# A change to a kernel

A Trainium2 kernel in Tile. Each change is traced through the code before it is run; then its result is given, and at the end why.

## The inputs

From the reference program:

~~~python
D_MODEL = 1024
BATCH = 1
SEQ = 512
DEPTH = 1
CTX_LEN = 256
GRID_W = 64
D_FOURIER = D_MODEL // 2
FOURIER_GROUPS = 4
FOURIER_GROUP_DIM = D_FOURIER // FOURIER_GROUPS
D_REC = D_MODEL - D_FOURIER
REC_HEADS = 4
REC_HEAD_DIM = D_REC // REC_HEADS
CHUNK = 64
SUB_CHUNK = 16
N_EXPERTS = 16
EC_CAPACITY_FACTOR = 2
D_EXPERT = 2816
NORM_EPS = 1e-6
D_IN = D_FOURIER + 5 * D_REC
N_ADA = 6
kernel_name = "hybrid_fnet_hgrn2_ec_moe_dit"
_drawn_inputs = setup_inputs
def setup_inputs(seed: int = 0) -> dict:
    key = jax.random.key(seed)
    ks = jax.random.split(key, 20)
    nrm = lambda k, shape, s: jax.random.normal(k, shape, jnp.float32) * s
    D = D_MODEL
    return {
        "x": nrm(ks[0], (BATCH, SEQ, D), 1.0),
        "c": nrm(ks[1], (BATCH, D), 1.0),
        "ctx": nrm(ks[2], (BATCH, CTX_LEN, D), 1.0),
        "c_ctx": nrm(ks[3], (D,), 1.0),
        "w_ada": nrm(ks[4], (DEPTH, D, N_ADA * D), 0.5 * D ** -0.5),
        "b_ada": nrm(ks[5], (DEPTH, N_ADA * D), 0.01),
        "g_mix": 1.0 + nrm(ks[6], (DEPTH, D), 0.02),
        "w_in": nrm(ks[7], (DEPTH, D, D_IN), D ** -0.5),
        "w_fourier": nrm(ks[8], (DEPTH, FOURIER_GROUPS, FOURIER_GROUP_DIM, FOURIER_GROUP_DIM), FOURIER_GROUP_DIM ** -0.5),
        "lb_logits": nrm(ks[9], (DEPTH + 1, 2, D_REC), 0.5),
        "g_rec": 1.0 + nrm(ks[10], (DEPTH, D_REC), 0.02),
        "w_out": nrm(ks[11], (DEPTH, D, D), D ** -0.5),
        "g_ffn": 1.0 + nrm(ks[12], (DEPTH, D), 0.02),
        "w_router": nrm(ks[13], (DEPTH, D, N_EXPERTS), D ** -0.5),
        "w_exp_gate": nrm(ks[14], (DEPTH, N_EXPERTS, D, D_EXPERT), D ** -0.5),
        "w_exp_up": nrm(ks[15], (DEPTH, N_EXPERTS, D, D_EXPERT), D ** -0.5),
        "w_exp_down": nrm(ks[16], (DEPTH, N_EXPERTS, D_EXPERT, D), D_EXPERT ** -0.5),
        "g_final": 1.0 + nrm(ks[17], (D,), 0.02),
    }
def setup_inputs(seed=0):
    import zlib
    import numpy as np
    out = dict(_drawn_inputs(seed))
    spreads = {}
    factors = {'ctx': 8.0,
     'c_ctx': 8.0,
     'b_ada': 5.599,
     'g_mix': 8.0,
     'lb_logits': 8.0,
     'g_rec': 8.0,
     'g_ffn': 8.0,
     'g_final': 2.871}
    for name, (base, spread) in spreads.items():
        noise = np.random.default_rng([zlib.crc32(name.encode()), seed]).standard_normal(out[name].shape)
        drawn = base * np.exp(spread * noise) if base else spread * noise
        out[name] = __import__('jax').numpy.asarray(drawn.astype(out[name].dtype))
    for name, factor in factors.items():
        out[name] = (out[name] * factor).astype(out[name].dtype)
    return out
~~~

## The kernel

This version passes the check below. Parts that the changes do not touch are left out, as marked.

~~~python
from contextlib import ExitStack
import numpy as np
import concourse.bass as bass
from concourse import mybir
from concourse._compat import with_exitstack
from concourse.masks import make_identity
F32 = mybir.dt.float32
F32R = mybir.dt.float32r
BF16 = mybir.dt.bfloat16
I32 = mybir.dt.int32
AF = mybir.ActivationFunctionType
ALU = mybir.AluOpType
AX = mybir.AxisListType
PSUM = bass.MemoryType.PSUM
P = 128
S = 512
CT = 256
D = 1024
NK = D // P
NH = 4
NE = 16
CAP = 64
DE = 2816
HALF = DE // 2
EPS = 1e-6
NROW = HALF // P
NSLOT_L = 7
NSLOT_R = 6
ADA_AT = (1, 4)
ADA_END = 5
TURN_AT = (6, 7)
WARM = (44, 0, 4, 0, 0)
TURN = 3.0
TURN1 = 1.3
INIT_AT = 4
CTXF = 3
C_COND = 0
C_BADA = 16
C_GMIX = 64
C_GFFN = 72
C_GREC = 80
C_GFIN = 84
C_VEC = 92
C_WR = 0
C_WF = 128
C_LB = 640
C_MAT = 656
K_CC = 0
K_SC = 128
K_MASK = 256
K_IOTA = 448
K_TRI = 512
K_ALL = 640
NPOS = S // 2 + 1
NEV = S // 4 + 1
def raw(ap, offset, dims):
    return bass.AP(ap.tensor, ap.offset + offset, [list(ap.ap[0])] + [list(d) for d in dims])
@with_exitstack
def hybrid_kernel(ctx: ExitStack, tc, x, ctxt, small, const, pos, w_ada, b_ada, w_in, w_out,
                  wg, wu, wd, out):
    nc = tc.nc
    nv, ns, ng, nt = nc.vector, nc.scalar, nc.gpsimd, nc.tensor
    ALL = slice(None)
    EN = mybir.EngineType
    front = ExitStack()
    ps = ctx.enter_context(tc.tile_pool(name="ps", bufs=1, space=PSUM))
    NB = {"acc": 4, "c": 2, "m": 1, "z": 1}
    def bank(tag, name):
        return ps.tile([P, 512], F32, tag=tag, bufs=NB[tag], name=name)
    pz = ctx.enter_context(tc.tile_pool(name="pz", bufs=1, side="left"))
    pk = tc.alloc_tile_pool(name="pk", bufs=1, side="left")
    p1b = tc.alloc_tile_pool(name="p1b", bufs=1, side="left")
    wst = tc.alloc_tile_pool(name="wst", bufs=1, side="right")
    hl = tc.alloc_tile_pool(name="hl", bufs=1, side="right")
    pc = tc.alloc_tile_pool(name="pc", bufs=1, side="left")
    sm = hl.tile([P, C_VEC], F32, name="sm")
    ns.dma_start(sm, small[:, :C_VEC])
    smm = hl.tile([P, C_MAT], F32, name="smm")
    cst = hl.tile([P, K_ALL], F32, name="cst")
    ident = pz.tile([P, P], F32, name="ident")
    make_identity(nc, ident)
    ones = pz.tile([P, 32], F32, name="ones")
    ng.memset(ones, 1.0)
    mhalf = pz.tile([P, 8], F32, name="mhalf")
    ng.memset(mhalf, -0.5)
    gt2b = pz.tile([P, 512], F32, name="gt2b")
    mask = cst[:, K_MASK:K_MASK + 192].rearrange("p (l t) -> p l t", l=6).bitcast(I32)
    one = ones[:, 0:1]
    def rms_scale(r_out, ss, n, width):
        nv.tensor_scalar(r_out, ss, 1.0 / width, EPS, op0=ALU.mult, op1=ALU.add)
        ng.tensor_tensor(r_out, r_out, mhalf[:, :n], op=ALU.pow)
    xlat = pk.tile([P, 4, D], F32, tag="rows", name="xlat")
    xctx = p1b.tile([P, 2, D], F32, tag="u", name="xctx")
    RB, SB = 4, 4
    def raw_tile(name):
        return wst.tile([P, 2, 512], F32, tag="raw", bufs=RB, name=name)
    def load_seg(col, kk, name):
        w = raw_tile(name)
        nc.sync.dma_start(w, w_in[kk * 256:(kk + 1) * 256, col:col + 512]
                          .rearrange("(a p) f -> p a f", p=P))
        return w
    def split_tile(w, name, low=None):
        wh = wst.tile([P, 2, 512], F32R, tag="wh", bufs=SB, name=f"{name}h")
        wl = wst.tile([P, 2, 512], F32R, tag="wl", bufs=SB, name=f"{name}l")
        ns.copy(wh, w)
        (low or nv).tensor_tensor(wl, w, wh.bitcast(F32), op=ALU.subtract)
        return wh, wl
    def mm3(o, a, b, start, stop):
        nt.matmul(o, lhsT=a[0], rhs=b[0], start=start, stop=False)
        nt.matmul(o, lhsT=a[1], rhs=b[0], start=False, stop=False)
        nt.matmul(o, lhsT=a[0], rhs=b[1], start=False, stop=stop)
    def pick(pair, sl):
        return (pair[0][sl], pair[1][sl])
    for i in range(4):
        nc.sync.dma_start(xlat[:, i, :], x[i * P:(i + 1) * P])
    cs = hl.tile([P, NK, 32], F32, name="cs")
    ng.memset(cs, 0.0)
    cond = sm[:, C_COND:C_COND + 16].rearrange("p (k r) -> p k r", r=2)
    csig = pz.tile([P, NK, 2], F32, name="csig")
    ns.activation(csig, cond, AF.Sigmoid)
    nv.tensor_tensor(cs[:, :, :2], cond, csig, op=ALU.mult)
    bada = sm[:, C_BADA:C_BADA + 48]
    def ada_mm(acc, k, j, w, n):
        nt.matmul(acc[32 * j:32 * j + 32, :n], lhsT=cs[:, k, :], rhs=w,
                  start=(k == 0), stop=(k == NK - 1), tile_position=(0, 32 * j))
    a1 = pz.tile([P, 2, NK], F32, name="a1")
    sh1 = pz.tile([P, 2, NK], F32, name="sh1")
    class AdaFirst:
        def __init__(self, n):
            self.n = n
            if n % 2 == 0:
                w = p1b.tile([P, 2, 4, 256], F32, tag="v", name=f"adaw{n}_v")
                self.w = [w[:, 0], w[:, 1]] + [pc.tile([P, 4, 256], F32, tag=f"fctx{d}", name=f"adaw{n}_{d}")
                                               for d in range(2)]
            else:
                self.w = [wst.tile([P, 4, 256], F32, tag="wh" if t % 2 else "wl", bufs=SB, name=f"adaw{n}_{t}")
                          for t in range(4)]
            for t, w in enumerate(self.w):
                k4, a = divmod(t, 2)
                c0 = a * D + n * 256
                nc.sync.dma_start(w, w_ada[k4 * 512:(k4 + 1) * 512, c0:c0 + 256].rearrange("(b p) d -> p b d", p=P))
        def part(self, t):
            if t == 0:
                self.acc = bank("m" if self.n == 0 else "z", f"adaA{self.n}")
            for b in range(4):
                for j in range(4):
                    ada_mm(self.acc, 4 * t + b, j, self.w[2 * t + j // 2][:, b, (j % 2) * P:(j % 2 + 1) * P], P)
        def finish(self):
            n = self.n
            hs = slice(2 * n, 2 * n + 2)
            row = pc.tile([P, P], F32, tag="gcc", bufs=2, name=f"adar{n}")
            nv.tensor_copy(row, self.acc[:, :P])
            tp = bank("m", f"adaT{n}")
            nt.transpose(tp[:, :P], row, ident)
            src = raw(tp[:], 0, [[1, 2], [32, 4]])
            t = pc.tile([P, 2, 2], F32, tag="adat", bufs=2, name=f"adat{n}")
            nv.tensor_tensor(t, src[:, :, 2:4], bada[:, 8 + 2 * n:10 + 2 * n][:, None].to_broadcast([P, 2, 2]),
                             op=ALU.add)
            nv.scalar_tensor_tensor(a1[:, :, hs], t, 1.0,
                                    sm[:, C_GMIX:C_GMIX + 8][:, None, hs].to_broadcast([P, 2, 2]),
                                    op0=ALU.add, op1=ALU.mult)
            nv.tensor_tensor(sh1[:, :, hs], src[:, :, 0:2], bada[:, hs][:, None].to_broadcast([P, 2, 2]),
                             op=ALU.add)
    fq = p1b.tile([P, NH, 3, S], F32, tag="fq", name="xT_")
    xT = fq.rearrange("p h a s -> p (h a s)").rearrange("p (k n) -> p k n", n=S + CT)
    ssq = pz.tile([P, 6], F32, name="ssq")
    rr = pz.tile([P, 6], F32, name="rr")
    def norm_rows(i, rows):
        junk = p1b.tile([P, D], F32, tag="gg", name=f"junk{i}")
        ns.activation(junk, rows, AF.Square, accum_out=ssq[:, i:i + 1])
        rms_scale(rr[:, i:i + 1], ssq[:, i:i + 1], 1, D)
        nv.tensor_scalar(rows, rows, rr[:, i:i + 1], None, op0=ALU.mult)
    def turn_lat(tp, k, i):
        nt.transpose(tp[:, i * P:(i + 1) * P], xlat[:, i, k * P:(k + 1) * P], ident)
    def evict_lat(tp, k):
        (ns.copy if k % 2 else nv.tensor_copy)(xT[:, k, :S], tp)
    def turn_ctx(k):
        tp = bank("c", f"xTc{k}")
        for a in range(2):
            for i in range(2):
                nt.transpose(tp[:, (2 * a + i) * P:(2 * a + i + 1) * P],
                             xctx[:, i, (k + a) * P:(k + a + 1) * P], ident)
        (ns.copy if k % 4 else nv.tensor_copy)(xT[:, k:k + 2, S:], tp.rearrange("p (a n) -> p a n", a=2))
    hlA = hl.tile([P, 2, 4, S], F32R, name="hlA")
    hl2 = tc.alloc_tile_pool(name="hl2", bufs=1, side="right")
    hlB = hl2.tile([P, 2, 4, S], F32R, name="hlB")
    def lat(k, sl=ALL):
        t = hlB if k < 4 else hlA
        return (t[:, 0, k % 4, sl], t[:, 1, k % 4, sl])
    hctx = (pc.tile([P, NK, CT], F32R, name="hctx_h"), pc.tile([P, NK, CT], F32R, name="hctx_l"))
    mods = pc.tile([P, 4, S], F32, tag="adaacc", name="mods")
    def modulate(k, r, between=None):
        src = xT[:, k, :S] if r == 0 else xT[:, k, S:]
        hi, lo = lat(k) if r == 0 else pick(hctx, (ALL, k))
        ns.activation(hi, src, AF.Identity, bias=sh1[:, r, k:k + 1], scale=a1[:, r, k:k + 1])
        m = mods[:, k % 4, :S if r == 0 else CT]
        nv.tensor_scalar(m, src, a1[:, r, k:k + 1], sh1[:, r, k:k + 1], op0=ALU.mult, op1=ALU.add)
        if between:
            between()
        nv.tensor_tensor(lo, m, hi.bitcast(F32), op=ALU.subtract)
    class Segment:
        def __init__(self, name, col, rows, with_ctx, low=None):
            self.name, self.col, self.rows, self.with_ctx = name, col, rows, with_ctx
            self.al, self.low = None, low
            self.loaded = {}
            self.parts = {}
            self.ahead, self.follow = False, None
        def split(self, kk, a, high=None, low=None):
            if kk not in self.loaded:
                self.load(kk)
            if a == 0:
                self.parts[kk] = [wst.tile([P, 2, 512], F32R, tag=t, bufs=SB, name=f"{self.name}{kk}{t}")
                                  for t in ("wh", "wl")]
            w, (wh, wl) = self.loaded[kk], self.parts[kk]
            (high or ns.copy)(wh[:, a], w[:, a])
            if low:
                low.tensor_tensor(wl[:, a], w[:, a], wh[:, a].bitcast(F32), op=ALU.subtract)
                return
            ng.tensor_tensor(wl[:, a], w[:, a], wh[:, a].bitcast(F32), op=ALU.subtract)
        def load(self, kk):
            self.loaded[kk] = load_seg(self.col, kk, f"{self.name}{kk}r")
        def units(self, kk):
            if self.al is None:
                self.al = [bank("acc", f"{self.name}_l{i}") for i in range(4)]
                self.ac = [bank("c", f"{self.name}_c{i}") for i in range(2)] if self.with_ctx else []
            if kk in self.parts:
                w2 = self.parts.pop(kk)
            else:
                if kk not in self.loaded:
                    self.load(kk)
                w2 = split_tile(self.loaded.pop(kk), f"{self.name}{kk}", self.low)
            for a in range(2):
                k = 2 * kk + a
                if self.ahead and kk + 1 < 4:
                    self.split(kk + 1, a)
                elif self.ahead and self.follow:
                    self.follow.split(0, a)
                st, sp = k == 0, k == NK - 1
                w = pick(w2, (ALL, a))
                for i in range(4):
                    cb = slice(i * P, (i + 1) * P)
                    if self.rows:
                        mm3(self.al[i], lat(k, cb), w, st, sp)
                    else:
                        mm3(self.al[i], pick(w, (ALL, cb)), lat(k), st, sp)
                    yield
                if self.with_ctx and self.rows:
                    for i in range(2):
                        mm3(self.ac[i], pick(hctx, (ALL, k, slice(i * P, (i + 1) * P))), w, st, sp)
                        yield
                elif self.with_ctx:
                    for i in range(4):
                        cb = slice(i * P, (i + 1) * P)
                        mm3(self.ac[i // 2][:, (i % 2) * CT:(i % 2 + 1) * CT],
                            pick(w, (ALL, cb)), pick(hctx, (ALL, k)),
                            st and i % 2 == 0, sp and i % 2 == 1)
                        if i % 2:
                            yield
        def step(self, kk):
            for _ in self.units(kk):
                pass
    class AdaGroup:
        def __init__(self, g):
            self.g, self.acc = g, None
        def step(self, k):
            g = self.g
            if self.acc is None:
                self.acc = pc.tile([P, 2, D], F32, tag="adaacc", name=f"adaacc{g}")
            w = (adabuf[0][:, 0:2], adabuf[0][:, 2:4], adabuf[1])[k % 3]
            nc.sync.dma_start(w, w_ada[k * P:(k + 1) * P, g * 2048:(g + 1) * 2048]
                              .rearrange("p (a d) -> p a d", a=2))
            for a in range(2):
                if k == 0:
                    nv.tensor_scalar(self.acc[:, a], w[:, a], cs[:, k, :1], None, op0=ALU.mult)
                else:
                    nv.scalar_tensor_tensor(self.acc[:, a], w[:, a], cs[:, k, :1], self.acc[:, a],
                                            op0=ALU.mult, op1=ALU.add)
        def finish(self):
            g = self.g
            brow = pc.tile([P, 512], F32, tag="gcc", bufs=2, name=f"brow{g}")
            ng.memset(brow, 0.0)
            for j in range(4):
                c0 = g * 2048 + j * 512
                ng.dma_start(brow[32 * j:32 * j + 1, :], b_ada[:, c0:c0 + 512])
            row = pc.tile([P, 512], F32, tag="gcc", bufs=2, name=f"adag{g}")
            acc = bank("z", f"ada{g}")
            for j in range(4):
                nt.matmul(acc[32 * j:32 * j + 32], lhsT=ones, rhs=self.acc[:, j // 2, (j % 2) * 512:(j % 2 + 1) * 512],
                          start=True, stop=True, tile_position=(0, 32 * j))
            nv.tensor_tensor(row, acc, brow, op=ALU.add)
            tp = bank("m", f"adagT{g}")
            for i in range(4):
                nt.transpose(tp[:, i * P:(i + 1) * P], row[:, i * P:(i + 1) * P], ident)
            return row, raw(tp[:], 0, [[32, 4], [P, 4]])
    sq = Segment("q", 512, False, False)
    sff = Segment("ff", 1536, False, True)
    sfb = Segment("fb", 2048, False, True)
    sv = Segment("v", 1024, True, True)
    sg = Segment("g", 2560, False, False, ng)
    su = Segment("u", 0, False, False, ng)
    opening = ExitStack()
    opening.enter_context(tc.manual_schedule(engines={EN.PE, EN.DVE, EN.Activation, EN.Pool, EN.SP}))
    idle = bank("z", "idle")
    def active(n):
        for _ in range(n):
            nt.transpose(idle[:, :P], ident, ident)
    active(WARM[0])
    ada = AdaFirst(0)
    for kk in range(2):
        sq.load(kk)
    tps = [bank("acc", f"xTp{k}") for k in range(4)]
    for i in range(4):
        norm_rows(i, xlat[:, i, :])
        for k in range(4):
            turn_lat(tps[k], k, i)
        active(WARM[1 + i])
        if i == 2:
            ada.part(0)
    for k in range(4):
        evict_lat(tps[k], k)
    ada.part(1)
    ada.finish()
    turned = {}
    for n in range(4):
        for k in (2 * n, 2 * n + 1):
            if n == 0:
                modulate(k, 0, lambda: sq.split(0, k, nv.tensor_copy, nv if k == 0 else ng))
            else:
                modulate(k, 0)
        for k in turned:
            evict_lat(turned[k], k)
        turned = {}
        if n < 3:
            ada = AdaFirst(n + 1)
            if n < 2:
                sq.load(n + 2)
        if n == 2:
            for i in range(2):
                nc.sync.dma_start(xctx[:, i, :], ctxt[i * P:(i + 1) * P])
            nc.sync.dma_start(smm, small[:, C_VEC:])
            nc.sync.dma_start(cst, const)
        for m, _ in enumerate(sq.units(n)):
            if n < 3 and m < 2:
                sq.split(n + 1, m)
            if n < 3 and m in ADA_AT:
                ada.part(ADA_AT.index(m))
            if n < 2 and m in TURN_AT:
                k = 4 + 2 * n + TURN_AT.index(m)
                turned[k] = bank("c", f"xTp{k}")
                for i in range(4):
                    turn_lat(turned[k], k, i)
            if n < 3 and m == ADA_END:
                ada.finish()
            if n == 3 and m == 0:
                for i in range(2):
                    norm_rows(4 + i, xctx[:, i, :])
    for k in range(0, NK, 2):
        turn_ctx(k)
    opening.close()
    lbl = smm[:, C_LB:C_LB + 16].rearrange("p (l q) -> p l q", l=2)
    lb = pz.tile([P, 2, NH], F32, name="lb")
    omlb = pz.tile([P, 2, NH], F32, name="omlb")
    lbt = pz.tile([P, 2, 8], F32, name="lbt")
    lbm = pz.tile([P, 8], F32, name="lbm")
    nv.tensor_tensor(lbm, lbl[:, 0, :], lbl[:, 1, :], op=ALU.max)
    nv.tensor_tensor(lbt, lbl, lbm[:, None, :].to_broadcast([P, 2, 8]), op=ALU.subtract)
    ns.activation(lbt, lbt, AF.Exp)
    nv.tensor_tensor(lbm, lbt[:, 0, :], lbt[:, 1, :], op=ALU.add)
    nv.reciprocal(lbm, lbm)
    nv.tensor_tensor(lb.rearrange("p a h -> p (a h)"), lbt[:, 0, :], lbm, op=ALU.mult)
    nv.tensor_scalar(omlb, lb, -1.0, 1.0, op0=ALU.mult, op1=ALU.add)
    for k in range(NK):
        modulate(k, 1)
    fq = p1b.tile([P, NH, 3, S], F32, tag="fq", name="fq")
    for i in range(NH):
        ns.activation(fq[:, i, 2, :], sq.al[i], AF.Sigmoid)
        nv.tensor_tensor(fq[:, i, 2, :], sq.al[i], fq[:, i, 2, :], op=ALU.mult)
    v_all = p1b.tile([P, 4, 512], F32, tag="v", name="v")
    v_lat = [v_all[:, i] for i in range(4)]
    s0 = p1b.tile([P, 2, NH, P], F32, name="s0")
    v_ctx = [pc.tile([P, 512], F32, name=f"vc{i}") for i in range(2)]
    fctx = [pc.tile([P, NH, CT], F32, tag=f"fctx{d}", name=f"fctx{d}") for d in range(2)]
    def gates_ctx(d, seg):
        for b in range(2):
            hs = slice(2 * b, 2 * b + 2)
            ns.activation(fctx[d][:, hs, :], seg.ac[b].rearrange("p (h n) -> p h n", h=2), AF.Sigmoid)
            for i in (2 * b, 2 * b + 1):
                nv.tensor_scalar(fctx[d][:, i, :], fctx[d][:, i, :], omlb[:, d, i:i + 1],
                                 lb[:, d, i:i + 1], op0=ALU.mult, op1=ALU.add)
    def gates_lat(d, seg, i):
        ns.activation(fq[:, i, d, :], seg.al[i], AF.Sigmoid)
        nv.tensor_scalar(fq[:, i, d, :], fq[:, i, d, :], omlb[:, d, i:i + 1], lb[:, d, i:i + 1],
                         op0=ALU.mult, op1=ALU.add)
    zero = pc.tile([P, CT], F32, name="zero")
    ng.memset(zero, 0.0)
    def ctx_states(d):
        gs = []
        for b in range(2):
            g = pc.tile([P, 2, CT], F32, tag="gcc", bufs=2, name=f"gcc{d}_{b}")
            ng.memset(g[:, :, CT - 1:CT] if d == 0 else g[:, :, 0:1], 1.0)
            for a in range(2):
                f = fctx[d][:, 2 * b + a, :]
                o, i_ = (g[:, a, CT - 2::-1], f[:, CT - 1:0:-1]) if d == 0 else (g[:, a, 1:], f[:, :CT - 1])
                nv.tensor_tensor_scan(o, i_, zero[:, :CT - 1], 1.0, ALU.mult, ALU.add)
            nv.scalar_tensor_tensor(g, fctx[d][:, 2 * b:2 * b + 2, :], -1.0, g, op0=ALU.add, op1=ALU.mult)
            gs.append(g)
        yield
        for b in range(2):
            tp = bank("m", f"kcT{d}_{b}")
            for a in range(2):
                for n in range(2):
                    nt.transpose(tp[:, (2 * a + n) * P:(2 * a + n + 1) * P], gs[b][:, a, n * P:(n + 1) * P], ident)
            kt = pc.tile([P, 4, P], F32, tag="kct", name=f"kct{d}_{b}")
            ns.copy(kt.rearrange("p a b -> p (a b)"), tp)
            yield
            so = bank("z", f"s0p{d}_{b}")
            for a in range(2):
                h = 2 * b + a
                for n in range(2):
                    nt.matmul(so[:, a * P:(a + 1) * P], lhsT=kt[:, 2 * a + n, :],
                              rhs=v_ctx[n][:, h * P:(h + 1) * P], start=(n == 0), stop=(n == 1))
            ns.activation(s0[:, d, 2 * b:2 * b + 2, :], so[:, :2 * P].rearrange("p (a e) -> p a e", a=2),
                          AF.Copy, scale=-1.0)
            yield
    adabuf = (pk.tile([P, 4, D], F32, tag="rows", name="adabuf0"),
              p1b.tile([P, 2, D], F32, tag="gg", name="adabuf1"))
    ag1, ag2 = AdaGroup(1), AdaGroup(2)
    for kk in range(4):
        sv.step(kk)
        ag1.step(2 * kk)
        ag1.step(2 * kk + 1)
    for i in range(4):
        ns.copy(v_lat[i], sv.al[i])
    for i in range(2):
        ns.copy(v_ctx[i], sv.ac[i])
    gt1b = hl.tile([P, D], F32, name="gt1b")
    arow1, atp = ag1.finish()
    sh2 = pz.tile([P, NK], F32, name="sh2")
    nv.tensor_copy(sh2.rearrange("p (j i) -> p j i", j=2), atp[:, 2:4, :])
    for j in range(2):
        src = arow1[32 * j:32 * j + 1, :]
        ns.dma_start(gt1b[:, j * 512:(j + 1) * 512],
                     bass.AP(src.tensor, src.offset, [list(src.ap[0]), [0, P], [1, 512]]))
    for kk in range(4):
        sff.step(kk)
        ag2.step(2 * kk)
        ag2.step(2 * kk + 1)
    gates_ctx(0, sff)
    for i in range(NH):
        gates_lat(0, sff, i)
    arow2, atp = ag2.finish()
    a2 = pz.tile([P, NK], F32, name="a2")
    nv.scalar_tensor_tensor(a2.rearrange("p (j i) -> p j i", j=2), atp[:, 0:2, :], 1.0,
                            sm[:, C_GFFN:C_GFFN + 8].rearrange("p (j i) -> p j i", j=2),
                            op0=ALU.add, op1=ALU.mult)
    for j in range(2):
        src = arow2[64 + 32 * j:65 + 32 * j, :]
        ns.dma_start(gt2b[64 * j:64 * j + 64, :],
                     bass.AP(src.tensor, src.offset, [list(src.ap[0]), [0, 64], [1, 512]]))
    cst0 = ctx_states(0)
    next(cst0)
    for kk in range(4):
        for n, _ in enumerate(sfb.units(kk)):
            if kk > 0 and n % 8 == 4:
                next(cst0, None)
    for _ in cst0:
        pass
    for i in range(2):
        gates_lat(1, sfb, i)
    gates_ctx(1, sfb)
    for i in range(2, NH):
        gates_lat(1, sfb, i)
    class Filler:
        def __init__(self):
            self.q = []
            self.due = []
            self.new = []
        def add(self, name, gen):
            self.q.append((name, gen))
        def post(self, fn):
            self.new.append(fn)
        def flush(self):
            for fn in self.due:
                fn()
            self.due, self.new = self.new, []
        def take(self, n):
            c = 0.0
            while n > 0 and self.q:
                try:
                    c = next(self.q[0][1]) or 0.65
# ... lines 491 to 498 left out
        def until(self, name):
            while any(nm == name for nm, _ in self.q):
                self.take(1)
    sg.ahead = su.ahead = True
    sg.follow = su
    for a in range(2):
        sg.split(0, a)
    gg = p1b.tile([P, NH, S], F32, tag="gg", name="gg")
    front.enter_context(tc.manual_schedule(engines={EN.PE, EN.DVE, EN.Activation, EN.Pool}))
    fill = Filler()
    early = pz.tile([P, 1], F32, name="early")
    ns.activation(early, fq[:, NH - 1, 1, :1], AF.Silu)
    def gate_out(i):
        ns.activation(gg[:, i, :], sg.al[i], AF.Silu)
    def g_units():
        for kk in range(4):
            for n, _ in enumerate(sg.units(kk)):
                if kk == 3 and n >= 4:
                    fill.post(lambda i=n - 4: gate_out(i))
                yield
# ... lines 519 to 522 left out
    ph = tc.alloc_tile_pool(name="ph", bufs=1, side="left", reuse_waits="tile")
    mr = pk.tile([P, 2, NH, S], F32R, tag="rows", name="mr")
    mrh = [mr[:, 0, h, :] for h in range(NH)]
    mrl = [mr[:, 1, h, :] for h in range(NH)]
    HEADS = {}
    INIT = {}
    def head_init(h):
        f, q = fq[:, h, 0:2, :], fq[:, h, 2, :]
        X = ph.tile([P, 4, S], F32, tag="X", bufs=2, name=f"X{h}")
        kms = {}
        def merge(B, g):
            if g == 0:
                kms[B] = ph.tile([P, S], F32, tag="km", bufs=2, name=f"km{h}_{B}")
            ns.copy(kms[B].rearrange("p (n g b) -> p n g b", g=2, b=B)[:, :, g, :],
                    X[:, 3 * g, :].rearrange("p (n g b) -> p n g b", g=2, b=B)[:, :, g, :])
        ks = ph.tile([P, S], F32, tag="ks", bufs=1, name=f"ks{h}")
        Ts = [f]
        n = S // 2
        while n >= 4:
            Ts.append(ph.tile([P, 2, n], F32, tag=f"T{S // n}", bufs=1 if n >= S // 8 else 2, name=f"T{h}_{S // n}"))
            n //= 2
        def decay(i):
            v = Ts[i].rearrange("p s (n g) -> p s n g", g=2)
            (ng if i < 3 else nv).tensor_tensor(Ts[i + 1], v[:, :, :, 0], v[:, :, :, 1], op=ALU.mult)
        nv.tensor_tensor(X[:, 1, :], f[:, 1, :], q, op=ALU.mult)
        ns.activation(X[:, 0, :], f[:, 0, :], AF.Identity, bias=one, scale=-1.0)
# ... lines 549 to 560 left out
    def head_scores(h):
        X, ks, kms, merge, Ts, decay = INIT.pop(h)
        f, q = fq[:, h, 0:2, :], fq[:, h, 2, :]
        at = ph.tile([P, 4, P], F32, tag="at", bufs=2, name=f"at{h}")
        dg = ph.tile([P, 4, 32], F32, tag="dg", bufs=2, name=f"dg{h}")
        def quads(l, kf, qf):
            b = bank("c", f"sc{h}_{l}")
            for c in range(4):
                for qd in range(4):
                    t0 = c * P + qd * 32
                    nt.matmul(b[32 * qd:32 * qd + 32, 32 * c:32 * c + 32],
                              lhsT=kf(t0), rhs=qf(t0), start=True, stop=True,
                              tile_position=(0, 32 * qd))
            return b[:, :P].rearrange("p (c t) -> p c t", c=4)
        def take_scores(l, sc):
            if l == 1:
                ns.copy(dg, sc)
            else:
                nv.copy_predicated(dg, mask[:, l][:, None, :].to_broadcast([P, 4, 32]), sc)
        B = 1
        l = 1
        while B < P:
# ... lines 583 to 588 left out
            else:
                sc = bank("c", f"sc{h}_b{B}")
                nq = P // B
                for c in range(4):
                    for qd in range(nq):
# ... lines 594 to 596 left out
                        nt.matmul(sc[B * qd:B * qd + B, B * c:B * c + B],
                                  lhsT=X[:, ksl, t0:t0 + B], rhs=X[:, qsl, tq:tq + B],
                                  start=True, stop=True, tile_position=(0, B * qd))
            n = S // (2 * B)
            XA = X[:, 0:2, :].rearrange("p s (n g b) -> p s n g b", g=2, b=B)[:, :, :, 0, :]
            XB = X[:, 2:4, :].rearrange("p s (n g b) -> p s n g b", g=2, b=B)[:, :, :, 1, :]
# ... lines 603 to 628 left out
    def head_out(h):
        X, T, at = HEADS.pop(h)
        hc = slice(h * P, (h + 1) * P)
        st = ph.tile([P, 2, 3, P], F32, tag="st", name=f"st{h}")
        order = ((0, 1, 2), (3, 2, 1))
        kts = []
        def turn_keys(d):
            tp = bank("mz"[d], f"ktp{h}_{d}")
            for i, c in enumerate(order[d]):
                nt.transpose(tp[:, i * P:(i + 1) * P], X[:, 3 * d, c * P:(c + 1) * P], ident)
            kt = ph.tile([P, 3, P], F32, tag="kt", bufs=2, name=f"kt{h}_{d}")
            kts.append(kt)
            fill.post(lambda: ns.copy(kt.rearrange("p a b -> p (a b)"), tp[:, :384]))
        def states(d):
            dp = bank("mz"[d], f"dS{h}_{d}")
            for i, c in enumerate(order[d]):
                nt.matmul(dp[:, i * P:(i + 1) * P], lhsT=kts[d][:, i, :], rhs=v_lat[c][:, hc],
                          start=True, stop=True)
            def update():
                for i, c in enumerate(order[d]):
                    prev = s0[:, d, h, :] if i == 0 else st[:, d, i - 1, :]
                    nv.scalar_tensor_tensor(st[:, d, i, :], prev, T[:, d, c:c + 1],
                                            dp[:, i * P:(i + 1) * P], op0=ALU.mult, op1=ALU.add)
            fill.post(update)
# ... lines 653 to 659 left out
        for c in range(4):
# ... lines 661 to 663 left out
            sb = s0[:, 1, h, :] if c == 3 else st[:, 1, 2 - c, :]
            nt.matmul(oc, lhsT=at[:, c, :], rhs=v_lat[c][:, hc], start=True, stop=False)
            nt.matmul(oc, lhsT=X[:, 2, tk], rhs=sf, start=False, stop=False)
            nt.matmul(oc, lhsT=X[:, 1, tk], rhs=sb, start=False, stop=True)
            if c == 1:
                yield
        y = ph.tile([P, 4, P], F32, tag="y", name=f"y{h}")
        ss = ph.tile([P, 4], F32, tag="oss", name=f"oss{h}")
        rh = ph.tile([P, 4], F32, tag="orr", name=f"orr{h}")
        tmp = ph.tile([P, S], F32, tag="ytmp", name=f"ytmp{h}")
        def squares():
            for c in range(4):
                ns.activation(y[:, c, :], op[:, c * P:(c + 1) * P], AF.Square, accum_out=ss[:, c:c + 1])
        def scaled():
            for c in range(4):
                ns.activation(y[:, c, :], op[:, c * P:(c + 1) * P], AF.Copy, scale=rh[:, c:c + 1])
        def gated():
            nv.scalar_tensor_tensor(tmp, op, sm[:, C_GREC + h:C_GREC + h + 1], gg[:, h, :],
                                    op0=ALU.mult, op1=ALU.mult)
# ... lines 683 to 692 left out
        yield
        (nv if h == NH - 1 else ng).tensor_tensor(mrl[h], tmp, mrh[h].bitcast(F32), op=ALU.subtract)
        yield
    raws, wos = {}, {}
    def load_out(k):
        raws[k] = raw_tile(f"wo{k}r")
        nc.sync.dma_start(raws[k].rearrange("p a f -> p (a f)"), w_out[k * P:(k + 1) * P, :])
    def gate_cols(k, a, eng):
        eng.tensor_tensor(raws[k][:, a], raws[k][:, a], gt1b[:, a * 512:(a + 1) * 512], op=ALU.mult)
    def split_high(k, a):
        if a == 0:
            wos[k] = [wst.tile([P, 2, 512], F32R, tag=t, bufs=SB, name=f"wo{k}{t}") for t in ("wh", "wl")]
        ns.copy(wos[k][0][:, a], raws[k][:, a])
    def split_low(k, a, eng):
        wh, wl = wos[k]
        eng.tensor_tensor(wl[:, a], raws[k][:, a], wh[:, a].bitcast(F32), op=ALU.subtract)
# ... lines 709 to 711 left out
    def out_mm(i, k, hf):
        mm3(oacc[i][hf], pick(mix[k], (ALL, slice(i * P, (i + 1) * P))), pick(wos[k], (ALL, hf)),
            k == 0, k == NK - 1)
    FT = {}
    H = S // 2
    def after_u():
        u_sb = p1b.tile([P, NH, S], F32, tag="u", name="u_sb")
        def wo_step(k, n):
            if n in (0, 2):
                gate_cols(k, n // 2, nv if k < 3 else ng)
            elif n in (3, 5):
                split_high(k, n // 4)
            elif n in (4, 6):
                split_low(k, n // 6, ng)
        for kk in range(4):
            for n, _ in enumerate(su.units(kk)):
                if kk == 3 and n >= 4:
                    fill.post(lambda i=n - 4: ns.copy(u_sb[:, i, :], su.al[i]))
                if kk == 2 and n == 0:
                    hl2.release()
                    FT["pt"] = pt = tc.alloc_tile_pool(name="pt", bufs=1, side="right", reuse_waits="tile")
                    ptab = pt.tile([P, 2, 2, NPOS], F32, name="ptab")
                    nc.sync.dma_start(ptab, pos.rearrange("p (a b n) -> p a b n", a=2, b=2))
                if n == 0:
                    load_out(kk)
# ... lines 737 to 739 left out
        ab = pt.tile([P, 2, 512], F32, name="ab")
        folds, fts, rs, o = {}, {}, {}, {}
        def prep(a):
            pb = bank("acc", f"abp{a}")
            nt.matmul(pb, lhsT=cst[:, K_CC + a * P:K_CC + (a + 1) * P], rhs=smm[:, C_WF:C_WF + 512],
                      start=True, stop=True)
            fill.post(lambda: ns.copy(ab[:, a, :], pb))
        def fold(g, eng):
            u = u_sb[:, g, :]
            fe = pt.tile([P, H], F32, tag="fe", bufs=2, name=f"fe{g}")
            be = pt.tile([P, 2], F32, tag="be", bufs=4, name=f"be{g}")
            ng.memset(fe[:, 0:1], 0.0)
            eng.tensor_tensor(fe[:, 1:], u[:, 1:H], u[:, S - 1:H:-1], op=ALU.add)
            eng.tensor_tensor(u[:, S - 1:H:-1], u[:, 1:H], u[:, S - 1:H:-1], op=ALU.subtract)
            eng.tensor_tensor(be[:, 0:1], u[:, 0:1], u[:, H:H + 1], op=ALU.add)
            eng.tensor_tensor(be[:, 1:2], u[:, 0:1], u[:, H:H + 1], op=ALU.subtract)
            folds[g] = fe, be
        def turned(g):
            fe, u = folds[g][0], u_sb[:, g, :]
            tp = bank("acc", f"fdT{g}")
            for a, src in enumerate((fe[:, :P], fe[:, P:], u[:, H:H + P], u[:, H + P:])):
                nt.transpose(tp[:, a * P:(a + 1) * P], src, ident)
            fts[g] = pt.tile([P, 4, P], F32, tag="fdt", bufs=2, name=f"fdt{g}")
            fill.post(lambda: ns.copy(fts[g].rearrange("p a b -> p (a b)"), tp))
        def positions(g):
            ft, be = fts[g], folds[g][1]
            rs[g] = r = pt.tile([P, 2, NPOS], F32, tag="pq", bufs=2, name=f"pq{g}")
# ... lines 767 to 773 left out
            def evict():
                ns.activation(r[:, 0, :NEV], pps[0][:, :NEV], AF.Identity, bias=be[:, 0:1])
                ns.activation(r[:, 0, NEV:], pps[0][:, NEV:NPOS], AF.Identity, bias=be[:, 1:2])
                ns.copy(r[:, 1, :], pps[1][:, :NPOS])
            fill.post(evict)
        def channels(g):
            o[g] = []
            for a in (1, 0):
                pp = bank("acc", f"fo{g}_{a}")
                nt.matmul(pp[:, :NPOS], lhsT=ab[:, a, g * P:(g + 1) * P], rhs=rs[g][:, a, :],
                          start=True, stop=True)
                o[g].append(pp)
            fill.post(lambda: ns.copy(rs[g][:, 1, :], o[g][0][:, :NPOS]))
            fill.post(lambda: out_rows(g))
        def out_rows(g):
            oc, bs = o[g][1], rs[g][:, 1, :]
            tmp = fts[g].rearrange("p a b -> p (a b)")
            nv.tensor_tensor(tmp[:, 0:H + 1:2], oc[:, :NEV], bs[:, :NEV], op=ALU.subtract)
            nv.tensor_tensor(tmp[:, 1:H:2], oc[:, NEV:NPOS], bs[:, NEV:NPOS], op=ALU.subtract)
            nv.tensor_tensor(tmp[:, S - 2:H:-2], oc[:, 1:NEV - 1], bs[:, 1:NEV - 1], op=ALU.add)
            nv.tensor_tensor(tmp[:, S - 1:H:-2], oc[:, NEV:NPOS], bs[:, NEV:NPOS], op=ALU.add)
        def out_split(g, low):
            tmp = fts[g].rearrange("p a b -> p (a b)")
            if low:
                ng.tensor_tensor(mf[:, 1, g, :], tmp, mf[:, 0, g, :].bitcast(F32), op=ALU.subtract)
            else:
                ns.copy(mf[:, 0, g, :], tmp)
        def out(i, k):
            for hf in range(2):
                out_mm(i, k, hf)
                yield 0.65
# ... lines 805 to 807 left out
        prep(1)
        fill.post(lambda: fold(1, ng))
        yield -0.43
        for g in (0, 2):
# ... lines 812 to 824 left out
            if g == 0:
                fill.post(lambda: fold(3, ng))
                fill.post(lambda: wo_step(3, 4))
            yield -1.7
# ... lines 829 to 832 left out
            channels(g + 1)
            fill.post(lambda g=g: out_split(g, False))
            yield 0.85
            yield 0
            fill.post(lambda g=g: out_split(g, True))
            fill.post(lambda g=g: out_split(g + 1, False))
            yield 0
            fill.post(lambda g=g: out_split(g + 1, True))
            yield -0.1
        for i in range(2):
# ... lines 843 to 847 left out
    def all_scores():
        for h in range(NH):
            scores = head_scores(h)
            while True:
                for _ in range(2):
                    fill.flush()
                if next(scores, 0) == 0:
                    break
                yield
            OUTS.append(Steps(head_out(h), (0.65, 1.3, 1.3, 1.3, 0, 0.43)))
    class Steps:
        def __init__(self, gen, costs=()):
            self.gen, self.costs, self.n = gen, costs, 0
        def cost(self):
            return self.costs[self.n] if self.n < len(self.costs) else 0
        def step(self):
            self.n += 1
            return next(self.gen, self) is not self
    OUTS, INITS = [], []
    def step_all():
        for lst in (OUTS, INITS):
            for g in list(lst):
                if not g.step():
                    lst.remove(g)
    PE = [0.0]
    def fill_to(t, n=99):
        while PE[0] < t and fill.q and n:
            n -= 1
            c = fill.take(1)
            PE[0] += abs(c)
            if c < 0:
                break
    for _ in head_init(0):
        fill.take(1)
    for n, _ in enumerate(all_scores()):
        PE[0] += 1.1 if n % 7 == 2 else 0.55
        if n % 7 == INIT_AT and n < 21:
            INITS.append(Steps(head_init(n // 7 + 1)))
        for g in OUTS:
# ... lines 887 to 902 left out
    for k in range(4, NK):
        load_out(k)
        for a in range(2):
            gate_cols(k, a, ng)
    front.close()
    front.enter_context(tc.manual_schedule(engines={EN.PE}))
# ... lines 909 to 912 left out
    px = tc.alloc_tile_pool(name="px", bufs=1, side="left", reuse_waits="tile")
    acc_x = px.tile([P, 4, D], F32, name="acc_x")
    wl_pool = tc.alloc_tile_pool(name="wl", bufs=1, side="left", reuse_waits="tile")
    nc.sync.dma_start(acc_x, x.rearrange("(i p) d -> p i d", p=P))
    oacc[3] = [bank("z", "op3_0"), bank("m", "op3_1")]
    for i in (2, 3):
# ... lines 919 to 926 left out
    pq = tc.alloc_tile_pool(name="pq", bufs=1, side="right")
    w2 = pq.tile([P, NK, NE], F32, name="w2")
    nv.tensor_tensor(w2, wr, a2[:, :, None].to_broadcast([P, NK, NE]), op=ALU.mult)
    aff = pz.tile([P, 4, NE], F32, name="aff")
    posm = pz.tile([P, 4, NE], F32, name="posm")
    rr2 = pz.tile([P, 4], F32, name="rr2")
    ss2 = pz.tile([P, 4], F32, name="ss2")
    mx = pz.tile([P, 4], F32, name="mx")
    sme = pz.tile([P, 4], F32, name="sme")
    b16 = pz.tile([P, NE], F32, name="b16")
    tri = pq.tile([P, 2, P], BF16, name="tri")
    nv.tensor_copy(tri[:, 0, :], cst[:, K_TRI:K_TRI + P])
    ng.memset(tri[:, 1, :], 1.0)
    iota = pz.tile([P, CAP], F32, name="iota")
    nv.tensor_copy(iota, cst[:, K_IOTA:K_IOTA + CAP])
    gcol = pz.tile([P, NK], F32, name="gcol")
    nv.tensor_copy(gcol, sm[:, C_GFIN:C_GFIN + NK])
    sh2r = pq.tile([P, NK, P], F32, tag="x2t", bufs=2, name="sh2r")
    ng.tensor_copy(sh2r, sh2[:, :, None].to_broadcast([P, NK, P]))
    cand = [pq.tile([NE, (CAP if i else 0) + P], F32, name=f"cand{i}") for i in range(4)]
    junk2 = pq.tile([P, D], F32, name="junk2")
    ssh = pq.tile([P, 4, 2], F32, name="ssh")
    x2ts = {}
    def finish(i, hf):
        for k in range(4, NK, 2):
            for kk in (k, k + 1):
                out_mm(i, kk, hf)
            if k + 2 < NK:
                yield
        hs = slice(hf * 512, (hf + 1) * 512)
        nv.tensor_tensor(acc_x[:, i, hs], oacc[i][hf], acc_x[:, i, hs], op=ALU.add)
        ns.activation(junk2[:, hs], acc_x[:, i, hs], AF.Square, accum_out=ssh[:, i, hf:hf + 1])
        yield
    def turn_rows(i, hf):
        if hf == 0:
            x2ts[i] = pq.tile([P, NK, P], F32, tag="x2t", bufs=2, name=f"x2t{i}")
        tp = bank("acc" if i < 3 else "c", f"x2tp{i}_{hf}")
        for a in range(4):
            k = 4 * hf + a
            nt.transpose(tp[:, a * P:(a + 1) * P], acc_x[:, i, k * P:(k + 1) * P], ident)
        (nv.tensor_copy if hf and i == 3 else ns.copy)(x2ts[i][:, 4 * hf:4 * hf + 4].rearrange("p a n -> p (a n)"), tp)
    def scale(i):
        r = rr2[:, i:i + 1]
        nv.tensor_scalar(r, ssh[:, i, 0:1], ssh[:, i, 1:2], 1.0 / D, op0=ALU.add, op1=ALU.mult)
        nv.tensor_scalar(r, r, EPS, None, op0=ALU.add)
        ng.tensor_tensor(r, r, mhalf[:, :1], op=ALU.pow)
    def logits(i):
        lp = bank("acc", f"lp{i}")
        for k in range(NK):
            nt.matmul(lp[:, :NE], lhsT=x2ts[i][:, k, :], rhs=w2[:, k, :], start=(k == 0), stop=(k == NK - 1))
        af = aff[:, i, :]
        nv.scalar_tensor_tensor(af, lp[:, :NE], rr2[:, i:i + 1], b16, op0=ALU.mult, op1=ALU.add)
        nv.tensor_reduce(mx[:, i:i + 1], af, axis=AX.X, op=ALU.max, negate=True)
        ns.activation(af, af, AF.Exp, bias=mx[:, i:i + 1], accum_out=sme[:, i:i + 1])
        nv.reciprocal(sme[:, i:i + 1], sme[:, i:i + 1])
        nv.tensor_scalar(af, af, sme[:, i:i + 1], None, op0=ALU.mult)
    def aff_rows(i):
        tp = bank("acc", f"affT{i}")
        nt.transpose(tp[:NE, :P], aff[:, i, :], ident)
        nv.tensor_copy(cand[i][:, CAP if i else 0:], tp[:NE, :P])
    m8 = pq.tile([NE, CAP // 8, 8], F32, name="m8")
    def top(n):
        for r in range(CAP // 8):
            o = cand[n + 1][:, 8 * r:8 * r + 8] if n < 3 else m8[:, r]
            nv.max(o, cand[n])
            if n < 3 or r < CAP // 8 - 1:
                nv.match_replace(cand[n], o, cand[n], -1.0)
    def router_shift():
        bp = bank("acc", "b16p")
        for k in range(NK):
            nt.matmul(bp[:, :NE], lhsT=sh2r[:, k, :], rhs=wr[:, k, :], start=(k == 0), stop=(k == NK - 1))
        ns.copy(b16, bp[:, :NE])
# ... lines 999 to 1019 left out
    xn = pk.tile([P, 4, D], F32, tag="rows", name="xn")
# ... lines 1021 to 1028 left out
    ge = pq.tile([P, 4, NE], F32, name="ge")
    tied = pq.tile([P, 4, 2, NE], BF16, name="tied")
# ... lines 1031 to 1039 left out
    need = pq.tile([P, NE], F32, name="need")
    tie = pq.tile([P, 4, NE], F32, name="tie")
# ... lines 1042 to 1052 left out
    wr_pool = tc.alloc_tile_pool(name="wr", bufs=1, side="right", reuse_waits="tile")
    nslot = NSLOT_L + NSLOT_R
    cnt = [0]
    def slot(name):
        i = cnt[0] % nslot
        cnt[0] += 1
        return (wl_pool if i < NSLOT_L else wr_pool).tile([P, DE], F32, tag=f"w{i}", name=name)
    ahead = {}
    def load_slot(src, name):
        if name in ahead:
            return ahead.pop(name)
        t = slot(name)
        nc.sync.dma_start(t, src)
        return t
    for n in range(nslot):
        w, nm = (wg, "g") if n < NK else (wu, "u")
        ahead[f"{nm}w0_{n % NK}"] = load_slot(w[0, n % NK * P:(n % NK + 1) * P, :], f"{nm}w0a_{n % NK}")
    pe = tc.alloc_tile_pool(name="pe", bufs=1, side="right", reuse_waits="tile")
    CH = ((0, 512), (512, 512), (1024, 384))
    def gather(xst, oh, e, k):
        if e == 0:
            gather.gp, o = bank("c", f"gp{e}_{k}"), 0
        else:
            if k % 4 == 0:
                gather.gp = bank("m", f"gp{e}_{k}")
            o = (k % 4) * P
        for i in range(4):
            nt.matmul(gather.gp[:, o:o + P], lhsT=xn[:, i, k * P:(k + 1) * P],
                      rhs=oh[:, i].rearrange("p a j -> p (a j)"), start=(i == 0), stop=(i == 3))
        ns.activation(xst[:, k].rearrange("p a j -> p (a j)"), gather.gp[:, o:o + P], AF.Identity,
                      bias=sh2[:, k:k + 1], scale=a2[:, k:k + 1])
    xst = None
    for e in range(NE):
        fresh = e % 2 == 0
        if fresh:
            oh = pe.tile([P, 4, 2, CAP], F32, tag="oh", name=f"oh{e}")
# ... lines 1089 to 1091 left out
            xst = pe.tile([P, NK, 2, CAP], F32, tag="xst", name=f"xst{e}")
            if e > 0:
                for k in range(NK):
                    gather(xst, oh, e, k)
        def up(w, name, first=False):
            b = [bank("acc", f"{name}{e}_{i}") for i in range(3)]
            if first:
                gather(xst, oh, e, 0)
            for k in range(NK):
                if first and k + 1 < NK:
                    gather(xst, oh, e, k + 1)
                t = load_slot(w[e, k * P:(k + 1) * P, :], f"{name}w{e}_{k}")
# ... lines 1104 to 1109 left out
        hid = pe.tile([P, HALF], F32, tag="hid", name=f"hid{e}")
# ... lines 1111 to 1115 left out
        ohg = pe.tile([P, 4, 2, CAP], F32, tag="ohg", name=f"ohg{e}")
# ... lines 1117 to 1123 left out
        oht = pe.tile([P, S], F32, tag="oht", name=f"oht{e}")
# ... lines 1125 to 1128 left out
        hidT = pe.tile([P, NROW, P], F32, tag="hidT", name=f"hidT{e}")
# ... lines 1130 to 1140 left out
        for s8 in range(8):
# ... lines 1142 to 1151 left out
            for r, dh, c0, n, o in runs:
                nt.matmul(db[64 * dh:64 * dh + 64, c0:c0 + n], lhsT=hidT[:, r, 64 * ih:64 * ih + 64],
                          rhs=t[:, o:o + n], start=(ih == 0 and r == 0),
                          stop=(ih == 1 and r == NROW - 1), tile_position=(0, 64 * dh))
        ye = pe.tile([P, 512], F32, tag="ye", name=f"ye{e}")
        nv.tensor_tensor(ye, db, gt2b, op=ALU.mult)
        for i in range(4):
            for dh in range(2):
                cb = bank("c", f"cb{e}_{i}_{dh}")
                hs = slice(64 * dh, 64 * dh + 64)
                nt.matmul(cb, lhsT=oht[hs, i * P:(i + 1) * P], rhs=ye[hs, :], start=True, stop=True,
                          tile_position=(64 * dh, 0))
                ds_ = slice(dh * 512, (dh + 1) * 512)
                nv.tensor_tensor(acc_x[:, i, ds_], cb, acc_x[:, i, ds_], op=ALU.add)
    gt2f = pe.tile([P, D], F32, tag="xst", name="gt2f")
    for a in range(2):
        for b in range(2):
            (ns.copy if a else ng.tensor_copy)(gt2f[64 * a:64 * a + 64, b * 512:(b + 1) * 512],
                                               gt2b[64 * b:64 * b + 64, :])
    gfin = pe.tile([P, HALF], F32, tag="hid", name="gfin")
# ... lines 1172 to 1176 left out
    ssf = pe.tile([P, 4, 5], F32, name="ssf")
    rf = pe.tile([P, 4], F32, name="rf")
    junkf = pe.tile([P, S], F32, tag="ohg", name="junkf")
    wdq = wd[NE - 1].rearrange("(h p r) d -> p h r d", h=2, p=P)
    BLOCKS = ((0, 256), (256, 256), (512, 256), (768, 128), (896, 128))
    def down_last(n):
# ... lines 1183 to 1185 left out
        for ih in range(2):
            if ih % nh == 0:
                t = slot(f"dw{NE - 1}_{n}_{ih}").rearrange("p (h r c) -> p h r c", h=nh, c=w)
            for r0, r1 in ((0, 4), (4, 8), (8, NROW)) if n == 4 else ((0, 6), (6, NROW)):
                nc.sync.dma_start(t[:, ih % nh, r0:r1], wdq[:, ih, r0:r1, c0:c0 + w])
            for r in range(NROW):
                hs = slice(64 * (r % 2), 64 * (r % 2) + 64)
                nt.matmul(db[hs, :w], lhsT=hidT[:, r, 64 * ih:64 * ih + 64], rhs=t[:, ih % nh, r, :],
                          start=(ih == 0 and r < 2), stop=(ih == 1 and r >= NROW - 2),
                          tile_position=(0, 64 * (r % 2)))
            if ih == 0:
                yield db
    def combine_last(n, db):
# ... lines 1199 to 1201 left out
        ye = pe.tile([P, 256], F32, tag="ye", name=f"yq{n}")
        nv.tensor_tensor(ye[:, :w], db[:, :w], gt2f[:, cs_], op=ALU.mult)
        nb = 2 if end else 512 // w
        for b in range(0, 4, nb):
            cb = bank("c", f"cq{n}_{b}")
            for a in range(nb):
                nt.matmul(cb[:, a * w:(a + 1) * w], lhsT=oht[:, (b + a) * P:(b + a + 1) * P], rhs=ye[:, :w],
                          start=True, stop=True)
            xs = acc_x[:, b:b + nb, cs_]
            nv.tensor_tensor(xs, cb[:, :nb * w].rearrange("p (a c) -> p a c", a=nb), xs, op=ALU.add)
            for i in range(b, b + nb):
                ns.activation(junkf[:, :w], acc_x[:, i, cs_], AF.Square, accum_out=ssf[:, i, n:n + 1])
            if not end:
                ng.tensor_tensor(xn[:, b:b + nb, cs_], xs, gfin[:, None, cs_].to_broadcast([P, nb, w]),
                                 op=ALU.mult)
                continue
# ... lines 1218 to 1220 left out
            for i in range(b, b + nb):
# ... lines 1222 to 1226 left out
                nv.scalar_tensor_tensor(xn[:, i, cs_], acc_x[:, i, cs_], r, gfin[:, cs_],
                                        op0=ALU.mult, op1=ALU.mult)
                (ns if i % 2 else nc.sync).dma_start(out[i * P:(i + 1) * P, :], xn[:, i, :])
    front.enter_context(tc.manual_schedule(engines={mybir.EngineType.PE}))
    last = None
# ... lines 1232 to 1270 left out
def kernel(**inputs):
# ... lines 1272 to 1287 left out
    ins = {
        "x": a["x"].reshape(S, D), "ctxt": a["ctx"].reshape(CT, D), "small": small,
        "const": cst, "pos": posf,
        "w_ada": a["w_ada"].reshape(D, 6 * D), "b_ada": a["b_ada"].reshape(1, 6 * D),
# ... lines 1292 to 1294 left out
    }
    nc = _bacc.Bacc("TRN2", target_bir_lowering=False, num_devices=1)
    arrays, args = {}, []
    for name, v in ins.items():
        v = np.ascontiguousarray(v)
        arrays[f"in_{name}_dram"] = v
        args.append(nc.dram_tensor(f"in_{name}_dram", v.shape, mybir.dt.from_np(v.dtype),
                                   kind="ExternalInput").ap())
    args.append(nc.dram_tensor("out_0_dram", (S, D), F32, kind="ExternalOutput").ap())
# ... lines 1304 to 1308 left out
~~~

## The check

Each version is built for the chip and then run in the instruction-level simulator with its race detector on. The run must end, and the outputs must be finite and agree with the reference within bounds. A version can fail by a data race, a semaphore race, a deadlock, NaN or inf, wrong values, a read of memory that it has not written, or a refusal by the build. The simulator fills memory that was never written with NaN and refuses most reads of bytes that still belong to an earlier tile. Tile gives a tile its slot at its first write; tiles of one tag take their slots in the order in which the code first writes them, while other ready work may be reordered; a deadlock over slots is found when the kernel is built.

## Change 1, to the kernel above

~~~diff
--- before.py
+++ after.py
@@ -29,6 +29,9 @@
 ADA_AT = (1, 4)
 ADA_END = 5
 TURN_AT = (6, 7)
+CTX_NORM = (1, 7)
+CTX_TURN = ((2, 2), (2, 4), (3, 1), (3, 3))
+CTX_MOD = ((2, 6), (3, 0), (3, 2), (3, 4))
 WARM = (44, 0, 4, 0, 0)
 TURN = 3.0
 TURN1 = 1.3
@@ -293,9 +296,9 @@
                 nt.transpose(tp[:, i * P:(i + 1) * P], row[:, i * P:(i + 1) * P], ident)
             return row, raw(tp[:], 0, [[32, 4], [P, 4]])
     sq = Segment("q", 512, False, False)
-    sff = Segment("ff", 1536, False, True)
-    sfb = Segment("fb", 2048, False, True)
-    sv = Segment("v", 1024, True, True)
+    sff = Segment("ff", 1536, False, True, ng)
+    sfb = Segment("fb", 2048, False, True, ng)
+    sv = Segment("v", 1024, True, True, ng)
     sg = Segment("g", 2560, False, False, ng)
     su = Segment("u", 0, False, False, ng)
     opening = ExitStack()
@@ -331,12 +334,13 @@
             evict_lat(turned[k], k)
         turned = {}
         if n < 3:
+            if n == 2:
+                for i in range(2):
+                    nc.sync.dma_start(xctx[:, i, :], ctxt[i * P:(i + 1) * P])
             ada = AdaFirst(n + 1)
             if n < 2:
                 sq.load(n + 2)
         if n == 2:
-            for i in range(2):
-                nc.sync.dma_start(xctx[:, i, :], ctxt[i * P:(i + 1) * P])
             nc.sync.dma_start(smm, small[:, C_VEC:])
             nc.sync.dma_start(cst, const)
         for m, _ in enumerate(sq.units(n)):
@@ -351,11 +355,15 @@
                     turn_lat(turned[k], k, i)
             if n < 3 and m == ADA_END:
                 ada.finish()
-            if n == 3 and m == 0:
+            if (n, m) == CTX_NORM:
                 for i in range(2):
                     norm_rows(4 + i, xctx[:, i, :])
-    for k in range(0, NK, 2):
-        turn_ctx(k)
+            if (n, m) in CTX_TURN:
+                turn_ctx(2 * CTX_TURN.index((n, m)))
+            if (n, m) in CTX_MOD:
+                k = 2 * CTX_MOD.index((n, m))
+                modulate(k, 1)
+                modulate(k + 1, 1)
     opening.close()
     lbl = smm[:, C_LB:C_LB + 16].rearrange("p (l q) -> p l q", l=2)
     lb = pz.tile([P, 2, NH], F32, name="lb")
~~~

### Trace

1. The diff, hunk by hunk.
- Hunk 1: adds `CTX_NORM = (1, 7)`, `CTX_TURN`, `CTX_MOD`, which are (n, m) positions in the opening loop.
- Hunk 2: `sff`, `sfb`, `sv` get `low = ng`; touches the `wl` subtract in `split_tile` (tags "raw", "wh", "wl").
- Hunk 3: the two DMAs into `xctx` (tag "u", pool `p1b`) move ahead of `ada = AdaFirst(n + 1)`, still under `if n == 2`.
- Hunk 4: `norm_rows(4 + i, xctx[:, i, :])` moves from (3, 0) to (1, 7); `turn_ctx` (PSUM tag "c", `xT[:, k:k+2, S:]`) moves into the loop; `modulate(k, 1)` is added inside the loop (`hctx`, `mods`, `a1`, `sh1`).

2. Range of m. `sq = Segment("q", 512, False, False)` has `with_ctx` false, so `units(kk)` yields once per `i` in `range(4)` for each `a` in `range(2)`: 8 yields, m = 0..7. This agrees with `TURN_AT = (6, 7)`. Position (1, 7) is therefore reached, at the last yield of trip n = 1. All entries of `CTX_TURN` and `CTX_MOD` have m ≤ 7 and are reached too.

3. Who writes `xctx` before its first read?
- The tile is `xctx = p1b.tile([P, 2, D], F32, tag="u", name="xctx")`.
- Its only loader is `nc.sync.dma_start(xctx[:, i, :], ctxt[i * P:(i + 1) * P])`, under `if n < 3:` and `if n == 2:`, at the head of trip n = 2.
- Trip n = 0: no access to `xctx`.
- Trip n = 1, head: `n == 2` is false, no DMA. m = 0, 1: `sq.split(2, m)`. m = 1, 4: `ada.part`. m = 5: `ada.finish()`. m = 6, 7: `turn_lat` for k = 6, 7.
- Trip n = 1, m = 7: `(n, m) == CTX_NORM` holds and `norm_rows(4, xctx[:, 0, :])` is traced. Its first instruction is `ns.activation(junk, rows, AF.Square, accum_out=ssq[:, i:i + 1])` with `rows = xctx[:, 0, :]`.
- No write under the name `xctx` precedes this in program order. Tag "u" has one other tile, `u_sb` in `after_u`, much later, so no earlier write belongs to it either.
- The first access to `xctx` is a read of 128 partitions × 4096 bytes that the kernel has not written. The same holds for `xctx[:, 1, :]` with i = 5.

4. Can scheduling put the DMA first? Dependencies come from the order of tracing. `norm_rows` ends with `nv.tensor_scalar(rows, rows, rr[:, i:i + 1], None, op0=ALU.mult)`, which reads and writes `xctx` in place. The DMA of trip n = 2 is traced later, so it is a write after these reads and after this write, and it is ordered behind them. No edge makes the `Square` wait for the load. The block also runs under `tc.manual_schedule(...)` with SP and Activation in the set. On every schedule the activation reads before the load lands.

5. What follows if the read is let through? The unwritten bytes are NaN or an earlier tile's. `ssq[:, 4:6]` and `rr[:, 4:6]` become NaN, through `rms_scale` and its GpSimd `pow`. The in-place product writes NaN into `xctx`. The DMA then overwrites both halves with raw `ctxt`. `turn_ctx` at (2, 2), (2, 4), (3, 1), (3, 3) transposes rows that were never normalised; with the factor 8.0 on `ctx` the context gates and `v_ctx` would be far from the reference. Among the printed lines `rr[:, 4:6]` has no later reader, so the NaN would not reach the output by that path. These are later effects; the unwritten read comes first. Tile gives the slot at the first write, and here a read precedes it; how the builder treats that is not stated, and the Trainium skill does not say.

6. Hunk 3 alone. At n = 2 the `xctx` DMAs are now issued on SP before the four loads of `AdaFirst(3)`, which take tags "wl" and "wh". Slot "u" has bufs 1 and `xctx` is its first tile, so the move adds no slot wait. The DMAs do wait for the `norm_rows` accesses of step 4; those depend on `junk` (tag "gg", each earlier `junk{i}` is released after its single activation) and `mhalf`, none of which waits on a later SP instruction. No cycle forms here.

7. PSUM tag "c", 2 slots. Trip n = 1 takes both at m = 6, 7 (`xTp6`, `xTp7`). `for k in turned: evict_lat(turned[k], k)` at the head of n = 2 reads them out. `turn_ctx(0)` at (2, 2) writes a new "c" tile after that, and its copy is traced directly behind its four transposes. Each of the four calls frees its bank in the same call. `TURN_AT` is guarded by `n < 2`, so nothing else holds "c" in trips 2 and 3. Two slots suffice.

8. Inputs of the added `modulate(k, 1)`.
- (2, 6): k = 0, 1; `xT[:, 0:2, S:]` comes from `turn_ctx(0)` at (2, 2).
- (3, 0): k = 2, 3; from `turn_ctx(2)` at (2, 4).
- (3, 2): k = 4, 5; from `turn_ctx(4)` at (3, 1).
- (3, 4): k = 6, 7; from `turn_ctx(6)` at (3, 3).
- `a1[:, 1, k]`, `sh1[:, 1, k]`: `finish` writes both r for `hs = slice(2 * n, 2 * n + 2)`; `AdaFirst(3)` finishes at (2, 5), earlier ones before. Columns 6, 7 are ready by (3, 4).
Every operand has a writer traced ahead of it.

9. `mods[:, k % 4, :CT]` is shared with the latent `modulate(k, 0)` at trip heads. At (2, 6) lanes 0, 1 were last used by k = 4, 5 at the head of n = 2; at (3, 0) lanes 2, 3 by k = 6, 7. Writer and reader are both VectorE instructions on one tile, which Tile orders as write after read.

10. The old `for k in range(NK): modulate(k, 1)` after `opening.close()` stays. It recomputes `hctx` from the same `xT`, before the second `fq` tile takes tag "fq". The repeat rewrites identical values and costs only time.

11. Hunk 2. `(low or nv).tensor_tensor(wl, w, wh.bitcast(F32), op=ALU.subtract)` now runs on GpSimd. `w`, `wh`, `wl` are all tiles of `wst` in SBUF, so the rule of the Trainium skill page "PSUM — Partial Sum Buffer", that GpSimd has no access to PSUM, is met. `Segment.split` already issues this form with an F32R output on `ng`. Its neighbours on GpSimd include memsets and the `brow` DMAs in `AdaGroup.finish`; each subtract needs its load, the ScalarE copy and a free slot of tag "wl". The page "SBUF — State Buffer" describes the shared port lock with VectorE as blocking for one instruction, a cost in time only.

12. Removed block. The `turn_ctx` loop after the trips carried only its "c" slot waits, which move with the calls. No tile is added, so space is unchanged.

13. Weighing. Steps 6 to 12 close. Step 3 does not: `CTX_NORM = (1, 7)` places `norm_rows` on `xctx` one trip before the load guarded by `if n == 2`. This is certain on every schedule and is met first, at the `Square` activation. NaN in `ssq`/`rr` ranks second, the unnormalised context giving wrong values third. A refusal at build for a read before any write is possible but rests on unstated builder behaviour. The forecast is a failure by a read of memory never written.

Verdict before the run: it reads memory that it has not written, or goes out of bounds (chance of passing: 2 in 100).

### Result

The version read memory that it had not written, or went out of bounds.

~~~text
RuntimeError: Attempt to read data for sbuf tensor xctx_91 (id: 14) accessed memory that's uninitialized
~~~

## Trying a fix

Step 3 found this fault: `xctx_91` in the message is the tile `xctx`, read by `norm_rows` at `CTX_NORM = (1, 7)` before its only load under `if n == 2:`. Loading it at the head of trip 1 keeps the early normalisation that the change wants.

~~~diff
--- before.py
+++ after.py
@@ -335,5 +335,5 @@
         turned = {}
         if n < 3:
-            if n == 2:
+            if n == 1:
                 for i in range(2):
                     nc.sync.dma_start(xctx[:, i, :], ctxt[i * P:(i + 1) * P])
~~~

Both halves of `xctx` are now written before the `Square` at (1, 7), and no later DMA overwrites the normalised rows that `turn_ctx` reads from (2, 2) on. The loads use the first tile of tag "u", so they wait on no slot, and no space is added. Two "c" banks still suffice. What remains is a fault that the first one hid, in the moved modulations or the GpSimd subtracts; steps 7 to 11 speak against one. Chance of passing: 91 in 100.

The patched version passed the check.

The patched version passes, which confirms that the load of `xctx` has to be traced before the norm at (1, 7); it was not run on a chip. The patch cures the fault: real rows are loaded, then normalised once. It gives up no part of the change and leaves the repeated `modulate(k, 1)` loop in place. No run tested the GpSimd subtracts or the moved turns alone, so neither is proven by itself.

## Why change 1 failed

The deciding rule comes from the code and the check: a tile's load must be traced before its first read, and unwritten memory may as a rule not be read. Before the change, a load at the head of trip n = 2 was early enough, because the norm came at `n == 3 and m == 0`.

A chip would be harmed too (not run): the later load overwrites the scaled rows, so the context enters `turn_ctx` unnormalised.

The trace in hindsight. Step 3 decided it, and step 4 closed the way out through scheduling. The result settles the doubt of steps 5 and 13: the build accepts a read before the first write, and the simulator refuses it at run time. The NaN and the unnormalised context of step 5 were not seen in a run; both follow from the same misplaced load, and the patched version has neither. Its pass agrees with steps 7 to 11 in the simulator, step 10 included, since it keeps the repeated loop. Step 6 weighed the loads at the head of trip n = 2; the patched version issues them one trip earlier. Step 5 limited its claim on `rr[:, 4:6]` to printed lines.

To carry over. When a change moves a consumer to an earlier (trip, step) position of an unrolled loop, find the trip in which the tile's load is traced and confirm that it still comes first; Tile orders a load traced later behind the reads, not ahead of them.
